# A change to a kernel

A Trainium2 kernel in raw Bass. Each change is traced through the code before it is run; then its result is given, and at the end why.

## The inputs

From the reference program:

~~~python
D_MODEL = 1024
BATCH = 1
SEQ = 512
DEPTH = 2
DEC_BATCH = 8
DEC_SEQ = 1
PAST_LEN = 1024
PAGE_SIZE = 128
N_EVEN = (DEPTH + 1) // 2
N_ODD = DEPTH // 2
A_WIDTH = D_MODEL // 2
DH_A = 128
H_A = A_WIDTH // DH_A
DK_B = 128
DV_B = 128
H_B = (D_MODEL // 2) // DK_B
PROJ_SPLITS = (A_WIDTH, 2 * A_WIDTH, 3 * A_WIDTH, 3 * A_WIDTH + H_B * DK_B,
               3 * A_WIDTH + 2 * H_B * DK_B, 3 * A_WIDTH + 2 * H_B * DK_B + H_B * DV_B)
N_PROJ = 3 * A_WIDTH + 2 * H_B * DK_B + 2 * H_B * DV_B
DILATED = ((128, 1), (512, 4), (2048, 16))
W_MAX = 2048
Q_BLOCK = 128
NUM_BUCKETS = 32
MAX_DISTANCE = 2048
HGRN_CHUNK = 64
POOL_WINDOWS = (2, 4, 8, 16)
POOL_GROUP = D_MODEL // 4
POOL_KEEP = 15
N_GROUPS = 4
EXPERTS_PER_GROUP = 8
N_EXPERTS = 32
TOP_K = 2
D_EXPERT = 512
MOE_BLOCK = 128
MOE_BLOCK_SMALL = 8
EPS = 1e-6
kernel_name = 'hybrid_dilated_hgrn2_pool_hmoe_step'
_drawn_inputs = setup_inputs
def setup_inputs(seed: int = 0) -> dict:
    key = jax.random.key(seed)
    ks = jax.random.split(key, 23)
    f32 = jnp.float32
    l_buf = min(W_MAX, PAST_LEN)
    def nrm(k, shape, scale):
        return jax.random.normal(k, shape, f32) * scale
    return {
        'x_prompt': nrm(ks[0], (BATCH, SEQ, D_MODEL), 1.0),
        'x_sample': nrm(ks[1], (DEC_BATCH, DEC_SEQ, D_MODEL), 1.0),
        'cache_win_k': nrm(ks[2], (N_EVEN, DEC_BATCH, l_buf, H_A, DH_A), 1.0),
        'cache_win_v': nrm(ks[3], (N_EVEN, DEC_BATCH, l_buf, H_A, DH_A), 1.0),
        'state_hgrn': nrm(ks[4], (N_EVEN, DEC_BATCH, H_B, DK_B, DV_B), 0.3),
        'state_pool': nrm(ks[5], (N_ODD, DEC_BATCH, POOL_KEEP, D_MODEL), 1.0),
        'rel_bias': nrm(ks[6], (NUM_BUCKETS, H_A), 0.5),
        'norm_mix': 1.0 + nrm(ks[7], (DEPTH, D_MODEL), 0.05),
        'norm_ffn': 1.0 + nrm(ks[8], (DEPTH, D_MODEL), 0.05),
        'norm_final': 1.0 + nrm(ks[9], (D_MODEL,), 0.05),
        'w_in': nrm(ks[10], (N_EVEN, D_MODEL, N_PROJ), D_MODEL ** -0.5),
        'w_out': nrm(ks[11], (N_EVEN, A_WIDTH + H_B * DV_B, D_MODEL), (A_WIDTH + H_B * DV_B) ** -0.5),
        'hgrn_lb': nrm(ks[12], (N_EVEN + 1, H_B * DK_B), 0.5),
        'hgrn_gnorm': 1.0 + nrm(ks[13], (N_EVEN, DV_B), 0.05),
        'pool_w': nrm(ks[14], (N_ODD, len(POOL_WINDOWS), POOL_GROUP, POOL_GROUP), POOL_GROUP ** -0.5),
        'pool_scale': 1.0 + nrm(ks[15], (N_ODD, D_MODEL), 0.05),
        'moe_wg_group': nrm(ks[16], (DEPTH, D_MODEL, N_GROUPS), D_MODEL ** -0.5),
        'moe_bg_group': nrm(ks[17], (DEPTH, N_GROUPS), 0.01),
        'moe_wg_exp': nrm(ks[18], (DEPTH, D_MODEL, N_EXPERTS), D_MODEL ** -0.5),
        'moe_bg_exp': nrm(ks[19], (DEPTH, N_EXPERTS), 0.01),
        'moe_w1': nrm(ks[20], (DEPTH, N_EXPERTS, D_MODEL, D_EXPERT), D_MODEL ** -0.5),
        'moe_w3': nrm(ks[21], (DEPTH, N_EXPERTS, D_MODEL, D_EXPERT), D_MODEL ** -0.5),
        'moe_w2': nrm(ks[22], (DEPTH, N_EXPERTS, D_EXPERT, D_MODEL), D_EXPERT ** -0.5),
    }
def setup_inputs(seed=0):
    import zlib
    import numpy as np
    out = dict(_drawn_inputs(seed))
    spreads = {}
    factors = {'moe_bg_group': 3.428, 'moe_bg_exp': 2.817}
    for name, (base, spread) in spreads.items():
        noise = np.random.default_rng([zlib.crc32(name.encode()), seed]).standard_normal(out[name].shape)
        drawn = base * np.exp(spread * noise) if base else spread * noise
        out[name] = __import__('jax').numpy.asarray(drawn.astype(out[name].dtype))
    for name, factor in factors.items():
        out[name] = (out[name] * factor).astype(out[name].dtype)
    return out
~~~

## The kernel

This version passes the check below. Parts that the changes do not touch are left out, as marked.

~~~python
from contextlib import ExitStack
import numpy as np
import concourse.bass as bass
from concourse import mybir
ALU = mybir.AluOpType
ACT = mybir.ActivationFunctionType
F32 = mybir.dt.float32
I32 = mybir.dt.int32
U32 = mybir.dt.uint32
AX = mybir.AxisListType
P = 128
D = 1024
KC = D // P
SEQ = 512
NT = SEQ // P
NB = 8
TILES = NT + 1
TOK = SEQ + NB
HEADS = 4
DH = 128
AW = HEADS * DH
NPROJ = 7 * AW
PAST = 1024
NG = 4
EPG = 8
NE = 32
FE = 512
FC = FE // P
CAP = 64
NOV = 2 * TOK // (CAP + 1)
SLOTS = (NE + NOV) * CAP
THR = (TOK + CAP - 1) // CAP
EPS = 1e-6
SCALE = DH ** -0.5
PIECE = 4096
RING = 6
NEG = -1e30
BRANCHES = ((128, 1), (512, 4), (2048, 16))
BUCKETS = 32
MAXD = 2048
WINDOWS = (2, 4, 8, 16)
KEEP = 15
LEVELS = (128, 64, 32, 16)
ROWW = 640
NDEC = 257
def rows_of(t):
    return P if t < NT else NB
def shape_constants():
    def bucket(d):
        big = 16 + np.floor(np.log(np.maximum(d, 1) / 16) / np.log(MAXD / 16) * 16).astype(np.int32)
        return np.where(d < 16, d, np.minimum(big, BUCKETS - 1))
    def columns(dist):
        dist = np.asarray(dist)
        ok = dist >= 0
        d = np.where(ok, dist, 0)
        mult = sum(((d % s == 0) & (d <= w) & ok).astype(np.int32) for w, s in BRANCHES)
        out = np.zeros((BUCKETS + 1, len(d)), np.float32)
        out[bucket(d), np.arange(len(d))] = mult > 0
        out[BUCKETS] = np.where(mult > 0, np.log(np.maximum(mult, 1)), NEG)
        return out
    prompt = columns(SEQ - 1 - np.arange(ROWW))
    p = np.arange(P)
    near = P - p
# ... lines 64 to 71 left out
    reset = np.broadcast_to((np.arange(SEQ) % P != 0).astype(np.float32), (P, SEQ))
    one = lambda a: np.broadcast_to(np.asarray(a, np.float32), (P, len(a)))
    valid = np.stack([(p < rows_of(k)) for k in range(TILES)], 1)
    square = np.concatenate([np.eye(P), np.ones((P, P)), s < t], 1)
    small = np.concatenate([one(np.arange(NE)), one(np.arange(NE) * CAP), one((np.arange(THR) + 1) * CAP), valid,
                            np.ones((P, NE))], 1)
    masks = np.concatenate(levels + [reset], 1)
    pool = np.zeros((P, 3, len(WINDOWS), P), np.float32)
    for g, w in enumerate(WINDOWS):
        own = ((s <= t) & (t - s < w)).astype(np.float32)
        before = (P + t - s < w).astype(np.float32)
        pool[:, 0, g] = own / np.minimum(w, t + 1) - np.eye(P)
        pool[:, 1, g] = own / w - np.eye(P)
        pool[:, 2, g] = before / w
    state = np.zeros((P, 2, len(WINDOWS), NB), np.float32)
    for g, w in enumerate(WINDOWS):
        for b in range(NB):
            state[b * KEEP + KEEP - (w - 1):(b + 1) * KEEP, 0, g, b] = 1 / w
            state[b, 1, g, b] = 1 / w - 1
    pools = np.concatenate([pool.reshape(P, -1), state.reshape(P, -1)], 1)
    return {k: np.ascontiguousarray(v, dtype=np.float32) for k, v in
            (("c_onehot", onehot), ("c_square", square), ("c_small", small), ("c_masks", masks), ("c_pool", pools))}
def build(nc, a, outs, consts):
    (y_prompt, y_sample, k_prompt, v_prompt, s_prompt, p_prompt, k_sample, v_sample, s_sample, p_sample) = outs
    slot_x = nc.dram_tensor("slot_x", (SLOTS, D), F32, kind="Internal").ap()
    slot_y = nc.dram_tensor("slot_y", (SLOTS, D), F32, kind="Internal").ap()
    bias_rows = nc.dram_tensor("bias_rows", (HEADS, P, ROWW), F32, kind="Internal").ap()
    with ExitStack() as ctx:
        ring = ctx.enter_context(nc.sbuf_tensor("ring", [P, RING, PIECE], F32))
        ARENA = 28600
        arena = ctx.enter_context(nc.sbuf_tensor("arena", [P, ARENA], F32))
        ps = ctx.enter_context(nc.psum_tensor("ps", [P, 8, 512], F32))
        def sem(name):
            return ctx.enter_context(nc.semaphore(name))
        def at(lo, *shape):
            n = int(np.prod(shape))
            assert lo + n <= ARENA, (lo, shape)
            v = arena[:, lo:lo + n]
            if len(shape) == 1:
                return v
            names = "abcd"[:len(shape)]
            return v.rearrange(f"p ({' '.join(names)}) -> p {' '.join(names)}",
                               **{k: s for k, s in zip(names, shape)})
        def wide(ap, shape, axis):
            return ap.unsqueeze(axis).broadcast_to(shape)
        hT = at(0, KC, TOK)
        catT = at(0, KC, TOK)
        qT = at(4160, HEADS, TOK)
        kT = at(6240, HEADS, TOK)
        vtok = at(8320, TILES, AW)
        qbT = at(10880, HEADS, TOK)
        fT = at(12960, HEADS, TOK)
        ib = at(15040, TILES, AW)
        gb = at(17600, TILES, AW)
        xin = [at(20160 + 1024 * i, D) for i in range(2)]
        hrow = at(22208, D)
        gain0 = at(23232, D)
        junk = at(24256, D)
        toep = at(20160, HEADS, SEQ)
        prob = [at(22208 + 512 * i, SEQ) for i in range(2)]
        probT = [at(23232 + 512 * i, NT, P) for i in range(2)]
        ktok = [at(24256 + 512 * i, AW) for i in range(2)]
        relx = at(25280, HEADS)
        relrep = at(25288, NB, HEADS)
        onehot = at(25320, ROWW + NDEC)
        brow = at(26220, ROWW)
        astat = at(26862, 96)
        keyT = [at(20160 + 1024 * i, 2 * HEADS, P) for i in range(2)]
        dscT = at(22208, 2, NB, HEADS)
        dlog = at(22272, NDEC)
# ... lines 142 to 157 left out
        smask = [at(24000 + 512 * i, 4, P) for i in range(2)]
        state = at(25024, HEADS, DH)
        sq = at(25536, HEADS, DH)
        gnb = at(26048, DH)
        ostage = at(26176, HEADS, DH)
        hstat = at(26688, 160)
        vonly = at(22208, AW)
        tmp_kv = at(22720, HEADS, DH)
        osq = at(23232, 32)
        osT = at(23264, HEADS, NB)
        gsT = at(23296, HEADS, NB)
        gncol = at(23328, 1)
        sstat = at(23332, 128)
        masks = at(26970, 4, P)
        reset = at(27482, SEQ)
        x = at(4160, TILES, D)
        hall = at(9280, TILES, D)
        xg = at(9280, D)
        yst = at(10304, D)
        gat = [at(9280 + 1024 * i, D) for i in range(4)]
        htile = at(14400, KC, P)
        wr = at(15424, 2, KC, NG + NE)
        rbias = at(16000, 2, NG + NE)
        xgT = at(16072, KC, 2 * CAP)
        sg = at(17096, FE)
        hact = at(17608, FE)
        hactT = at(26900, FC, 2 * CAP)
        gain = [at(18120 + 1024 * i, D) for i in range(2)]
        R = 20168
        lg = at(R, TILES, NG + NE)
        g8 = at(R + 180, TILES, 8)
# ... lines 189 to 205 left out
        dbase = at(R + 1669, NE)
        ovf = at(R + 1701, NOV)
        cmp = at(R + 1725, NE, THR)
        assert THR * NE <= 320 and NOV <= 24
        poolc = at(22216, 3, len(WINDOWS), P)
        poolstate = at(22216 + 1536, 2, len(WINDOWS), NB)
# ... lines 212 to 215 left out
        spare = at(26900, D)
        ecmp = at(2048, NOV, NE)
        C = 28000
        ident = at(C, P)
# ... lines 220 to 226 left out
        ones32 = small[:, 2 * NE + THR + TILES:]
        M = C + 384 + 3 * NE + THR + TILES
        ssq = at(M, TILES)
        rms = at(M + 5, TILES)
        gates = at(M + 10, TILES, 2)
        slotu = at(M + 20, TILES, 2).bitcast(U32)
        slotf = at(M + 30, TILES, 2)
        tables = [at(lo, NOV + 1).bitcast(I32) for lo in (M + 40, M + 85)]
        lbl = at(M + 65, 2, HEADS)
        lb = at(M + 73, HEADS)
        oml = at(M + 77, HEADS)
        lbs = at(M + 81, HEADS)
        assert M + 85 + NOV + 1 <= ARENA and NOV + 1 <= 25
        consts_in = sem("consts_in")
        masks_in = sem("masks_in")
        x_in = [sem(f"x_in{i}") for i in range(2)]
        gain_in = sem("gain_in")
        meansq = sem("meansq")
        root = sem("root")
        h_ready = sem("h_ready")
        h_turned = sem("h_turned")
        hT_ready = sem("hT_ready")
        w_in = [sem(f"w_in{i}") for i in range(7)]
        kv_in = [sem(f"kv_in{i}") for i in range(4)]
        kv_used = sem("kv_used")
        state_in = sem("state_in")
        wout_in = [sem(f"wout_in{i}") for i in range(2)]
        unit_done = sem("unit_done")
        unit_out = sem("unit_out")
        kt_turned = sem("kt_turned")
        ktok_ready = sem("ktok_ready")
# ... lines 258 to 261 left out
        brow_done = sem("brow_done")
        brow_ready = sem("brow_ready")
        brow_stored = sem("brow_stored")
        toep_in = sem("toep_in")
        logit_done = sem("logit_done")
        logit_ready = sem("logit_ready")
# ... lines 268 to 288 left out
        vs_stored = sem("vs_stored")
        zeros_ready = sem("zeros_ready")
        slots_cleared = sem("slots_cleared")
        lb_in = sem("lb_in")
        lb_exp = sem("lb_exp")
# ... lines 294 to 349 left out
        y_final = sem("y_final")
        wt_in = [sem(f"wt_in{i}") for i in range(RING)]
        w1_used = sem("w1_used")
        xg_in = sem("xg_in")
# ... lines 354 to 363 left out
        PAIRS = NE // 2
# ... lines 365 to 368 left out
        TURNED, COLUMNS, PRODUCTS, SILU, GATED, ACT_TURNED, ACT_COLUMNS, ROWS, OUT = range(1, 10)
        def over_count(j, step):
            return 9 * j + step
        FIRST = 14
        UNITS = [4, 8, 13, 17, 21, 26, 31]
        def piece_slot(half, j):
            return (FIRST + 2 * j + half) % RING
        w1v = ring[:, :, :].rearrange("p s (k f) -> p s k f", k=KC)
        w2v = ring[:, :, :].rearrange("p s (k d) -> p s k d", k=FC)
        kvv = ring[:, :, :].rearrange("p s (b w t c) -> p s b w t c", b=2, w=2, t=2)
        stv = ring[:, 11 % RING, :].rearrange("p (b h v) -> p b h v", b=NB, h=HEADS)
        xp = a["x_prompt"].rearrange("b (t p) d -> p (b t) d", p=P)
        xs = a["x_sample"].rearrange("b t d -> (b t) d")
        def x_rows(t):
            return xp[:, t, :] if t < NT else xs
        def gate_rows(name, layer, e):
            return a[name][layer, bass.ds(e, 1), :, :].rearrange("a (k p) f -> p (a k) f", p=P)
        def slot_rows(tensor, block):
            return tensor[bass.ds(block * CAP, CAP), :]
        def chained(eng, signal):
            n = [0]
            def link(instruction):
                n[0] += 1
                instruction.then_inc(signal, 1)
                eng.wait_ge(signal, n[0])
            return link
        block = ctx.enter_context(nc.Block())
        @block.sync
        def _(sp):
            for t in range(TILES):
                if t >= 2:
                    sp.wait_ge(h_ready, t - 1)
                sp.dma_start(xin[t % 2][0:rows_of(t)], x_rows(t)).then_inc(x_in[t % 2], 16)
                if t == 1:
                    for c in range(RING):
                        sp.dma_start(w1v[:, c], a["w_in"][0, :, c * AW:(c + 1) * AW].rearrange(
                            "(k p) f -> p k f", p=P)).then_inc(w_in[c], 16)
            sp.wait_ge(unit_done, UNITS[1 - 1])
            sp.dma_start(w1v[:, 0], a["w_in"][0, :, 6 * AW:7 * AW].rearrange(
                "(k p) f -> p k f", p=P)).then_inc(w_in[6], 16)
            for c in range(4):
                sp.wait_ge(unit_done, UNITS[c + 1])
                for b in range(2):
                    for w, name in enumerate(("cache_win_k", "cache_win_v")):
                        src = a[name][0, 2 * c + b].rearrange("r h d -> r (h d)")
                        dst = kvv[:, (7 + c) % RING, b, w]
                        for to, of in ((dst[:, 0, :], src[PAST - P:PAST, :]),
                                       (dst[0:96, 1, :], src[512:893:4, :]),
                                       (dst[96:P, 1, :], src[0:497:16, :])):
                            sp.dma_start(to, of).then_inc(kv_in[c], 16)
            sp.wait_ge(unit_done, UNITS[6 - 1])
            sp.dma_start(stv[:, :, :, :], a["state_hgrn"][0].rearrange("b h k v -> k b h v")).then_inc(state_in, 16)
            for c in range(2):
                if c == 0:
                    sp.wait_ge(unit_done, UNITS[7 - 1])
                else:
                    sp.wait_ge(kv_used, 1)
                sp.dma_start(w1v[:, (12 + c) % RING], a["w_out"][0, :, c * 512:(c + 1) * 512].rearrange(
                    "(k p) f -> p k f", p=P)).then_inc(wout_in[c], 16)
            def load(l, e, half, j, before):
                if before is not None:
                    sp.wait_ge((w1_used, h_done, y_done)[j], before)
                s = piece_slot(half, j)
                name = ("moe_w1", "moe_w3", "moe_w2")[j]
                sp.dma_start(w2v[:, s] if j == 2 else w1v[:, s], gate_rows(name, l, e)).then_inc(wt_in[s], 16)
            for l in range(2):
                for j in range(3):
# ... lines 436 to 446 left out
                sp.wait_ge(slots_ready, l + 1)
                n_over = sp.value_load(tables[l][0:1, NOV:NOV + 1], min_val=0, max_val=NOV)
                with sp.If(n_over > 0):
                    sp.wait_ge(y_done, PAIRS * (l + 1))
                    with sp.Fori(0, NOV) as j:
                        with sp.If(n_over > j):
                            e = sp.value_load(tables[l][0:1, bass.ds(j, 1)], min_val=0, max_val=NE - 1)
                            for k, name in enumerate(("moe_w1", "moe_w3", "moe_w2")):
                                s = piece_slot(0, k)
                                dst = w2v[:, s] if k == 2 else w1v[:, s]
                                sp.dma_start(dst, gate_rows(name, l, e)).then_inc(over_in[l], 16)
                            sp.wait_ge(over_step[l], over_count(j, ROWS))
                            sp.sem_inc(over_seen, 1)
                        with sp.Else():
                            sp.nop()
                    sp.nop()
                with sp.Else():
                    sp.nop()
                sp.nop()
        @block.gpsimd
        def _(pool):
            zero = gb[:, 0:2, :].rearrange("p a b -> p (a b)")
            nc.gpsimd.memset(zero, 0.0).then_inc(zeros_ready, 1)
            for l in range(2):
                pool.wait_ge(slots_ready, l + 1)
                if l == 0:
                    pool.wait_ge(slots_cleared, 32)
                for t in range(TILES):
                    for k in range(2):
                        n = rows_of(t)
                        pool.indirect_dma_start(
                            out=slot_x[:, :], out_offset=bass.IndirectOffsetOnAxis(ap=slotu[0:n, t, k:k + 1], axis=0),
                            in_=hall[0:n, t, :], in_offset=None).then_inc(scattered, 16)
                pool.wait_ge(y_all_stored[l], 1)
                for t in range(TILES):
                    for k in range(2):
                        n = rows_of(t)
                        g = TILES * l + t
                        if t >= 2:
                            pool.wait_ge(gat_used, g - 1)
                        pool.indirect_dma_start(
                            out=gat[2 * (t % 2) + k][0:n, :], out_offset=None, in_=slot_y[:, :],
                            in_offset=bass.IndirectOffsetOnAxis(ap=slotu[0:n, t, k:k + 1], axis=0),
                        ).then_inc(gathered[t % 2], 16)
        @block.scalar
        def _(act):
            link = chained(act, act_chain)
            act.dma_start(gain0, a["norm_mix"][0:1, :].partition_broadcast(P).rearrange("p a d -> p (a d)")).then_inc(gain_in, 16)
            act.dma_start(at(C, 384), consts["c_square"]).then_inc(consts_in, 16)
            act.dma_start(small, consts["c_small"]).then_inc(consts_in, 16)
            with nc.allow_non_contiguous_dma(reason="1024 words of the gates' lower bound, once"):
                for j in range(2):
                    act.dma_start(lbl[:, j, :], a["hgrn_lb"][j].rearrange("(h k) -> k h", k=P)).then_inc(lb_in, 16)
            act.dma_start(at(26970, 4 * P + SEQ), consts["c_masks"]).then_inc(masks_in, 16)
            act.dma_start(onehot[0:BUCKETS + 1], consts["c_onehot"]).then_inc(rel_in, 16)
            act.dma_start(relx[0:BUCKETS, :], a["rel_bias"]).then_inc(rel_in, 16)
            act.wait_ge(zeros_ready, 1)
            act.dma_start(slot_x.rearrange("(p j) d -> p j d", p=P),
                          wide(gb[:, 0:2, :].rearrange("p a b -> p (a b)"), [P, SLOTS // P, D], 1)).then_inc(slots_cleared, 16)
            act.dma_start(slot_y[NE * CAP:SLOTS, :].rearrange("(p j) d -> p j d", p=P),
                          wide(gb[:, 0:2, :].rearrange("p a b -> p (a b)"), [P, NOV * CAP // P, D], 1)).then_inc(slots_cleared, 16)
            def roots(t, m):
                act.wait_ge(meansq, m + 1)
                nc.scalar.activation(rms[0:rows_of(t), t:t + 1], ssq[0:rows_of(t), t:t + 1], ACT.Sqrt).then_inc(root, 1)
            for t in range(TILES):
                n = rows_of(t)
                roots(t, t)
                act.wait_ge(h_turned, t + 1)
                b = 2 * (t % 2)
                nc.scalar.activation(hT[:, :, t * P:t * P + n],
                                     ps[:, b:b + 2, :].rearrange("p b (k c) -> p (b k) c", k=4)[:, :, 0:n],
                                     ACT.Copy).then_inc(hT_ready, 1)
            unit = 0
            for c in range(7):
                if c in (0, 1, 3, 4):
                    dst = {0: qT, 1: kT, 3: qbT, 4: fT}[c]
                    fn = {0: ACT.Copy, 1: ACT.Copy, 3: ACT.Silu, 4: ACT.Sigmoid}[c]
                    for h in range(HEADS):
                        act.wait_ge(unit_done, unit + 1)
                        nc.scalar.activation(dst[:, h, 0:SEQ], ps[:, unit % 2, :], fn)
                        nc.scalar.activation(dst[:, h, SEQ:TOK], ps[:, 2 + unit % 2, 0:NB], fn).then_inc(unit_out, 1)
                        unit += 1
                else:
                    dst = {2: vtok, 5: ib, 6: gb}[c]
                    fn = ACT.Silu if c == 6 else ACT.Copy
                    if c == 6:
                        act.wait_ge(slots_cleared, 32)
                    for t in range(TILES):
                        n = rows_of(t)
                        act.wait_ge(unit_done, unit + 1)
                        nc.scalar.activation(dst[0:n, t, :], ps[0:n, unit % 2, :], fn).then_inc(unit_out, 1)
                        unit += 1
                if c == 2:
                    act.wait_ge(unit_out, unit)
                    act.dma_start(v_prompt.rearrange("a b (t p) h d -> p (a b t) (h d)", p=P), vtok[:, 0:NT, :]).then_inc(stored, 16)
                    act.dma_start(v_sample.rearrange("a b t h d -> (a b t) (h d)"), vtok[0:NB, NT, :]).then_inc(vs_stored, 16)
            for t in range(TILES):
                n = rows_of(t)
                act.wait_ge(kt_turned, t + 1)
                if t >= 2:
                    act.wait_ge(ktok_stored[t % 2], 16 * (t // 2))
                nc.scalar.activation(ktok[t % 2][0:n, :], ps[0:n, 4 + t % 2, :], ACT.Copy).then_inc(ktok_ready, 1)
                act.wait_ge(ktok_ready, t + 1)
                dst = (k_prompt.rearrange("a b (t p) h d -> p (a b t) (h d)", p=P)[:, t, :] if t < NT
                       else k_sample.rearrange("a b t h d -> (a b t) (h d)"))
                act.dma_start(dst, ktok[t % 2][0:n, :]).then_inc(ktok_stored[t % 2], 16)
            act.wait_ge(brow_ready, 1)
            act.dma_start(bias_rows, wide(brow[0:HEADS], [HEADS, P, ROWW], 1)).then_inc(brow_stored, 16)
            act.wait_ge(brow_stored, 16)
            act.dma_start(toep, bass.AP(bias_rows.tensor, P - 1, [[ROWW - 1, P], [P * ROWW, HEADS], [1, SEQ]])).then_inc(toep_in, 16)
            for n in range(HEADS * NT):
                i = n % NT
                w = (i + 1) * P
                act.wait_ge(logit_ready, n + 1)
                nc.scalar.activation(prob[n % 2][:, 0:w], prob[n % 2][:, 0:w], ACT.Exp,
                                     bias=astat[:, n:n + 1], accum_out=astat[:, 16 + n:17 + n]).then_inc(prob_ready, 1)
                act.wait_ge(prob_turned, n + 1)
                nc.scalar.activation(probT[n % 2][:, 0:i + 1, :],
                                     ps[:, 2 + n % 2, 0:w].rearrange("p (a b) -> p a b", b=P), ACT.Copy).then_inc(probT_ready, 1)
            for b in range(NB):
                act.wait_ge(key_turned, b + 1)
                if b == 0:
                    act.wait_ge(att_out, HEADS * NT)
                p2 = 2 * (b % 2)
                nc.scalar.activation(keyT[b % 2][:, :, :],
# ... lines 572 to 626 left out
            for t in range(TILES):
                act.dma_start(x[0:rows_of(t), t, :], x_rows(t)).then_inc(xres_in, 16)
            act.dma_start(gain[1], a["norm_ffn"][0:1, :].partition_broadcast(P).rearrange("p a d -> p (a d)")).then_inc(router_in, 16)
            for l in range(2):
# ... lines 631 to 633 left out
                act.dma_start(rbias[:, l, NG:], a["moe_bg_exp"][l:l + 1, :].partition_broadcast(P).rearrange("p a d -> p (a d)")).then_inc(router_in, 16)
            act.dma_start(at(22216, 1536 + 64), consts["c_pool"]).then_inc(pool_in, 16)
            act.dma_start(prev[0:NB * KEEP], a["state_pool"][0].rearrange("b r d -> (b r) d")).then_inc(pool_in, 16)
            act.dma_start(pscale, a["pool_scale"].partition_broadcast(P).rearrange("p a d -> p (a d)")).then_inc(pool_in, 16)
            act.dma_start(gain[0], a["norm_mix"][1:2, :].partition_broadcast(P).rearrange("p a d -> p (a d)")).then_inc(pool_in, 16)
            def experts(l):
                for t in range(TILES):
                    m = TILES * (1 if l == 0 else 3) + t
                    g = TILES * l + t
                    roots(t, m)
                    n = rows_of(t)
                    act.wait_ge(hn_turned, g + 1)
                    if g:
# ... lines 647 to 653 left out
                def load_rows(i):
                    act.dma_start(xg, slot_x[bass.ds(i * 2 * CAP, 2 * CAP), :]).then_inc(xg_in, 16)
                def pair(i, first, last):
                    if not last:
                        act.wait_ge(x_turned, PAIRS * l + i + 1)
                        load_rows(i + 1)
                    act.wait_ge(h_done, PAIRS * l + i + 1)
                    nc.scalar.activation(sg, ps[:, 2, :], ACT.Silu).then_inc(silu_ready, 1)
                    act.wait_ge(y_done, PAIRS * l + i + 1)
                    if not first:
                        act.wait_ge(y_stored, 16 * PAIRS * l + 16 * i)
                    nc.scalar.activation(yst, ps[:, 5:7, :].rearrange("p a b -> p (a b)"), ACT.Copy).then_inc(y_out, 1)
                    act.wait_ge(y_out, PAIRS * l + i + 1)
                    act.dma_start(slot_y[bass.ds(i * 2 * CAP, 2 * CAP), :], yst).then_inc(y_stored, 16)
                act.wait_ge(scattered, 16 * 2 * TILES * (l + 1))
                load_rows(0)
# ... lines 670 to 673 left out
                act.wait_ge(y_stored, 16 * PAIRS * (l + 1))
                n_over = act.value_load(tables[l][0:1, NOV:NOV + 1], min_val=0, max_val=NOV)
                with act.If(n_over > 0):
                    with act.Fori(0, NOV) as j:
                        with act.If(n_over > j):
                            act.dma_start(xg[0:CAP, :], slot_rows(slot_x, NE + j)).then_inc(over_in[l], 16)
                            act.wait_ge(over_step[l], over_count(j, PRODUCTS))
                            nc.scalar.activation(sg[0:CAP], ps[0:CAP, 2, :], ACT.Silu).then_inc(over_step[l], 1)
                            act.wait_ge(over_step[l], over_count(j, ROWS))
                            nc.scalar.activation(yst[0:CAP, :], ps[0:CAP, 5:7, :].rearrange("p a b -> p (a b)"),
                                                 ACT.Copy).then_inc(over_step[l], 1)
                            act.wait_ge(over_step[l], over_count(j, OUT))
                            act.dma_start(slot_rows(slot_y, NE + j), yst[0:CAP, :]).then_inc(over_stored[l], 16)
                            act.wait_ge(over_stored[l], 16 * j + 16)
                            act.sem_inc(over_seen, 1)
# ... lines 689 to 701 left out
            for t in range(TILES):
                n = rows_of(t)
                act.wait_ge(mix_done, t + 1)
                if t:
# ... lines 706 to 719 left out
            for t in range(TILES):
# ... lines 721 to 723 left out
                dst = y_prompt.rearrange("b (t p) d -> p (b t) d", p=P)[:, t, :] if t < NT else y_sample.rearrange("b t d -> (b t) d")
                act.dma_start(dst, x[0:rows_of(t), t, :]).then_inc(stored, 16)
            act.wait_ge(stored, 16 * (3 + TILES))
            act.wait_ge(vs_stored, 16)
# ... lines 728 to 732 left out
        def _(dve):
            link = chained(dve, dve_chain)
            V = nc.vector
            def norm(x_of, h_of, gain_of, count, before=None, after=None):
                def squares(t):
                    n = rows_of(t)
                    if before:
                        before(t)
                    link(V.tensor_tensor_reduce(junk_of[0][0:n], x_of(t), x_of(t), 1.0, 0.0, ALU.mult, ALU.add,
                                                ssq[0:n, t:t + 1]))
                    V.tensor_scalar(ssq[0:n, t:t + 1], ssq[0:n, t:t + 1], 1.0 / D, EPS, ALU.mult, ALU.add).then_inc(meansq, 1)
                def scaled(t):
                    n = rows_of(t)
                    dve.wait_ge(root, count + t + 1)
                    link(V.reciprocal(rms[0:n, t:t + 1], rms[0:n, t:t + 1]))
                    if after:
                        after(t)
                    return V.scalar_tensor_tensor(h_of(t), x_of(t), rms[0:n, t:t + 1], gain_of[0:n], ALU.mult, ALU.mult)
                return squares, scaled
            junk_of = [junk]
            squares, scaled = norm(
                lambda t: xin[t % 2][0:rows_of(t)], lambda t: hrow[0:rows_of(t)], gain0, 0,
                before=lambda t: dve.wait_ge(x_in[t % 2], 16 * (t // 2 + 1)),
                after=lambda t: dve.wait_ge(h_turned, t) if t else dve.wait_ge(gain_in, 16))
            squares(0)
            for t in range(TILES):
                if t + 1 < TILES:
                    if t + 1 < TILES:
                        squares(t + 1)
                scaled(t).then_inc(h_ready, 1)
            dve.wait_ge(rel_in, 32)
            V.memset(relx[BUCKETS:BUCKETS + 1, :], 1.0).then_inc(rel_ready, 1)
            dve.wait_ge(rel_ready, 1)
            V.tensor_copy(relrep[0:BUCKETS + 1], wide(relx[0:BUCKETS + 1, :], [BUCKETS + 1, NB, HEADS], 1)).then_inc(rel_ready, 1)
            dve.wait_ge(brow_done, 1)
            V.tensor_copy(brow[0:HEADS], ps[0:HEADS, 6:8, :].rearrange("p a b -> p (a b)")[:, 0:ROWW]).then_inc(brow_ready, 1)
            dve.wait_ge(lb_in, 32)
            link(V.tensor_tensor(lbs, lbl[:, 0, :], lbl[:, 1, :], ALU.max))
            V.tensor_tensor(lbl, lbl, wide(lbs, [P, 2, HEADS], 1), ALU.subtract).then_inc(lbl_ready, 1)
            def logits(n):
                h, i = n // NT, n % NT
                w = (i + 1) * P
                dve.wait_ge(logit_done, n + 1)
                if n >= 2:
                    dve.wait_ge(prob_turned, n - 1)
                if n == 0:
                    dve.wait_ge(toep_in, 16)
                link(V.scalar_tensor_tensor(prob[n % 2][:, 0:w], ps[:, n % 2, 0:w], SCALE, toep[:, h, SEQ - w:SEQ], ALU.mult, ALU.add))
                V.tensor_reduce(astat[:, n:n + 1], prob[n % 2][:, 0:w], AX.X, ALU.max, negate=True).then_inc(logit_ready, 1)
            def normed(n):
                w = (n % NT + 1) * P
                dve.wait_ge(prob_ready, n + 1)
                link(V.reciprocal(astat[:, 32 + n:33 + n], astat[:, 16 + n:17 + n]))
                V.tensor_scalar(prob[n % 2][:, 0:w], prob[n % 2][:, 0:w], astat[:, 32 + n:33 + n], None, ALU.mult).then_inc(prob_normed, 1)
            def out_heads(n):
                h, i = n // NT, n % NT
                dve.wait_ge(att_done, n + 1)
                V.tensor_copy(catT[:, h, i * P:(i + 1) * P], ps[:, 4 + n % 2, 0:P]).then_inc(att_out, 1)
# ... lines 791 to 820 left out
            dve.wait_ge(att_out, HEADS * NT + 1)
            dve.wait_ge(masks_in, 16)
            def blocks(ap, n):
                return ap.rearrange("p (b n) -> p b n", n=n)
# ... lines 825 to 834 left out
                def differ(n, at_):
                    V.tensor_tensor(blocks(ldif, n), blocks(lcum, n),
                                    blocks(lcum, n)[:, :, at_:at_ + 1].broadcast_to([P, SEQ // n, n]), ALU.subtract).then_inc(dif_ready, 1)
                def exped(step):
                    dve.wait_ge(exp_ready, 6 * h + step + 1)
# ... lines 840 to 878 left out
            for t in range(NT):
# ... lines 880 to 887 left out
                o_ = ib[:, t, :].rearrange("p (h v) -> p h v", h=HEADS)
                link(V.tensor_tensor(ostage, o_, wide(r_, [P, HEADS, DH], 2), ALU.mult))
                link(V.tensor_tensor(ostage, ostage, wide(gnb, [P, HEADS, DH], 1), ALU.mult))
                V.tensor_tensor(ostage.rearrange("p h v -> p (h v)"), ostage.rearrange("p h v -> p (h v)"), gb[:, t, :],
                                ALU.mult).then_inc(og_ready, 1)
            dve.wait_ge(state_in, 16)
# ... lines 894 to 926 left out
            for t in range(TILES):
                n = rows_of(t)
                dve.wait_ge(wo_done, 2 * (t + 1))
                if t == 0:
# ... lines 931 to 933 left out
            def experts(l):
                squares, scaled = norm(lambda t: x[0:rows_of(t), t, :], lambda t: hall[0:rows_of(t), t, :], gain[1],
                                       TILES * (1 if l == 0 else 3))
                junk_of[0] = spare
# ... lines 938 to 945 left out
                def logit(t):
                    n = rows_of(t)
                    dve.wait_ge(rlog_done, TILES * l + t + 1)
                    link(V.tensor_tensor(lg[0:n, t, :], ps[0:n, 4 + t % 2, 0:NG + NE], rbias[0:n, l, :], ALU.add))
# ... lines 950 to 962 left out
                link(V.tensor_copy(gsel.unsqueeze(2), gi8[:, :, 0:1]))
                link(V.tensor_tensor(g4, wide(iota[:, 0:NG], [P, TILES, NG], 1), wide(gsel, [P, TILES, NG], 2), ALU.is_equal))
                for t in range(TILES):
                    link(V.tensor_tensor(sel[:, t], lg[:, t, NG:].rearrange("p (g e) -> p g e", g=NG),
                                         wide(g4[:, t, :], [P, NG, EPG], 2), ALU.mult))
                for t in range(TILES):
                    link(V.tensor_reduce(e8[:, t, :], sel[:, t].rearrange("p g e -> p e g"), AX.X, ALU.add))
# ... lines 970 to 974 left out
                link(V.tensor_copy(eid, ei8[:, :, 0:2]))
                link(V.scalar_tensor_tensor(eid, wide(gsel, [P, TILES, 2], 2), float(EPG), eid, ALU.mult, ALU.add))
                for t in range(TILES):
                    link(V.tensor_tensor(oh[:, t], wide(iota, [P, 2, NE], 1), wide(eid[:, t, :], [P, 2, NE], 2), ALU.is_equal))
                link(V.tensor_tensor(mem, oh[:, :, 0, :], oh[:, :, 1, :], ALU.add))
                V.tensor_tensor(mem, mem, wide(valid, [P, TILES, NE], 2), ALU.mult).then_inc(mem_ready, 1)
                dve.wait_ge(gexp_ready, l + 1)
                link(V.tensor_reduce(gden, dexp[:, :, 0:NG], AX.X, ALU.add))
# ... lines 983 to 989 left out
                count = ps[:, 7, 0:NE]
                link(V.tensor_tensor(cmp, wide(count, [P, NE, THR], 2), wide(thr, [P, NE, THR], 1), ALU.is_gt))
                link(V.tensor_reduce(novx, cmp, AX.X, ALU.add))
                link(V.tensor_tensor_scan(ovend, ones32, novx, 0.0, ALU.mult, ALU.add))
                link(V.tensor_tensor(dbase, ovend, novx, ALU.subtract))
                link(V.tensor_scalar(dbase, dbase, float(CAP), float((NE - 1) * CAP), ALU.mult, ALU.add))
                link(V.tensor_tensor(dbase, dbase, ebase, ALU.subtract))
                link(V.tensor_scalar(over, rank, float(CAP), None, ALU.is_ge))
# ... lines 998 to 1007 left out
                link(V.tensor_copy(tables[l][:, 0:NOV], ovf))
                V.tensor_copy(tables[l][:, NOV:NOV + 1], ovend[:, NE - 1:NE]).then_inc(slots_ready, 1)
                def gated(i, first):
                    dve.wait_ge(silu_ready, PAIRS * l + i + 1)
                    if not first:
                        dve.wait_ge(hact_turned, PAIRS * l + i)
                    V.tensor_tensor(hact, sg, ps[:, 3, :], ALU.mult).then_inc(hact_ready, 1)
                    dve.wait_ge(hact_turned, PAIRS * l + i + 1)
                    if not first:
                        dve.wait_ge(y_done, PAIRS * l + i)
                    V.tensor_copy(hactT.rearrange("p k c -> p (k c)"), ps[:, 4, :]).then_inc(hactT_ready, 1)
                def columns(i, first):
                    dve.wait_ge(x_turned, PAIRS * l + i + 1)
                    if not first:
                        dve.wait_ge(h_done, PAIRS * l + i)
                    V.tensor_copy(xgT.rearrange("p k c -> p (k c)"), ps[:, 0:2, :].rearrange("p a b -> p (a b)")).then_inc(xT_ready, 1)
# ... lines 1024 to 1031 left out
                with dve.If(n_over > 0):
                    with dve.Fori(0, NOV) as j:
                        with dve.If(n_over > j):
                            dve.wait_ge(over_step[l], over_count(j, TURNED))
                            V.tensor_copy(xgT[:, :, 0:CAP], ps[:, 0, :].rearrange("p (k c) -> p k c", k=KC)).then_inc(over_step[l], 1)
                            dve.wait_ge(over_step[l], over_count(j, SILU))
                            V.tensor_tensor(hact[0:CAP], sg[0:CAP], ps[0:CAP, 3, :], ALU.mult).then_inc(over_step[l], 1)
                            dve.wait_ge(over_step[l], over_count(j, ACT_TURNED))
                            V.tensor_copy(hactT[:, :, 0:CAP], ps[:, 4, 0:FC * CAP].rearrange("p (k c) -> p k c", k=FC)).then_inc(over_step[l], 1)
                        with dve.Else():
                            dve.nop()
# ... lines 1043 to 1077 left out
        def _(pe):
            T = nc.tensor
            pe.wait_ge(consts_in, 32)
            for t in range(TILES):
                n = rows_of(t)
                pe.wait_ge(h_ready, t + 1)
                if t >= 2:
                    pe.wait_ge(hT_ready, t - 1)
# ... lines 1086 to 1094 left out
            for c in range(7):
                slot = c % RING
                pe.wait_ge(w_in[c], 16)
                for m in range(HEADS if c in (0, 1, 3, 4) else TILES):
                    if unit >= 2:
                        pe.wait_ge(unit_out, unit - 1)
                    for k in range(KC):
# ... lines 1102 to 1105 left out
                        else:
                            n = rows_of(m)
                            last = T.matmul(ps[0:n, unit % 2, :], hT[:, k, m * P:m * P + n], w1v[:, slot, k, :],
                                            start=(k == 0), stop=(k == KC - 1))
                    last.then_inc(unit_done, 1)
                    unit += 1
            units = unit
# ... lines 1113 to 1122 left out
            def scores(n):
                h, i = n // NT, n % NT
                if n >= 2:
                    pe.wait_ge(logit_ready, n - 1)
                T.matmul(ps[:, n % 2, 0:(i + 1) * P], qT[:, h, i * P:(i + 1) * P], kT[:, h, 0:(i + 1) * P],
                         start=True, stop=True).then_inc(logit_done, 1)
# ... lines 1129 to 1149 left out
            def key_scores(b):
                pe.wait_ge(keyT_ready, b + 1)
                for t in range(2):
                    for h in range(HEADS):
                        c = t * 32 + b * HEADS + h
                        last = T.matmul(ps[:, 4, c:c + 1], keyT[b % 2][:, HEADS * t + h, :], qT[:, h, SEQ + b:SEQ + b + 1],
                                        start=True, stop=True)
                last.then_inc(dscore_done if b == NB - 1 else dscore_part, 1)
# ... lines 1158 to 1254 left out
            def products(j, halves):
                for k in range(KC):
                    for half in halves:
                        r_ = slice(half * CAP, (half + 1) * CAP)
                        last = T.matmul(ps[r_, 2 + j, :], xgT[:, k, r_], w1v[:, piece_slot(half, j), k, :],
                                        start=(k == 0), stop=(k == KC - 1))
                return last
            def results(halves):
                for c in range(2):
                    for k in range(FC):
                        for half in halves:
                            r_ = slice(half * CAP, (half + 1) * CAP)
                            last = T.matmul(ps[r_, 5 + c, :], hactT[:, k, r_], w2v[:, piece_slot(half, 2), k, c * 512:(c + 1) * 512],
                                            start=(k == 0), stop=(k == FC - 1))
                return last
# ... lines 1270 to 1295 left out
                def turn(i, first):
                    pe.wait_ge(xg_in, 16 * PAIRS * l + 16 * i + 16)
                    if not first:
                        pe.wait_ge(xT_ready, PAIRS * l + i)
                    for k in range(KC):
                        last = T.transpose(ps[:, k // 4, (k % 4) * P:(k % 4 + 1) * P], xg[:, k * P:(k + 1) * P], ident)
                    last.then_inc(x_turned, 1)
# ... lines 1303 to 1384 left out
_INS = ["x_prompt", "x_sample", "cache_win_k", "cache_win_v", "state_hgrn", "state_pool", "rel_bias", "norm_mix",
        "norm_ffn", "norm_final", "w_in", "w_out", "hgrn_lb", "hgrn_gnorm", "pool_w", "pool_scale", "moe_wg_group",
        "moe_bg_group", "moe_wg_exp", "moe_bg_exp", "moe_w1", "moe_w3", "moe_w2"]
_OUTS = [(1, SEQ, D), (NB, 1, D), (1, 1, SEQ, HEADS, DH), (1, 1, SEQ, HEADS, DH), (1, 1, HEADS, DH, DH), (1, 1, KEEP, D),
         (1, NB, 1, HEADS, DH), (1, NB, 1, HEADS, DH), (1, NB, HEADS, DH, DH), (1, NB, 1, D)]
def kernel(**inputs):
# ... lines 1391 to 1395 left out
    arrays, a, consts = {}, {}, {}
    for name in _INS:
        v = _np.ascontiguousarray(inputs[name])
        arrays[f"in_{name}"] = v
        a[name] = nc.dram_tensor(f"in_{name}", v.shape, _mybir.dt.from_np(v.dtype), kind="ExternalInput").ap()
    for name, v in shape_constants().items():
        arrays[name] = v
        consts[name] = nc.dram_tensor(name, v.shape, _mybir.dt.from_np(v.dtype), kind="ExternalInput").ap()
    outs = [nc.dram_tensor(f"out_{i}", s, _mybir.dt.float32, kind="ExternalOutput").ap() for i, s in enumerate(_OUTS)]
# ... lines 1405 to 1408 left out
~~~

## The check

Each version is built for the chip and then run in the instruction-level simulator with its race detector on. The run must end, and the outputs must be finite and agree with the reference within bounds. A version can fail by a data race, a semaphore race, a deadlock, NaN or inf, wrong values, a read of memory that it has not written, or a refusal by the build. The simulator fills memory that was never written with NaN and refuses most reads of bytes that still belong to an earlier tile.

## Change 1, to the kernel above

~~~diff
--- before.py
+++ after.py
@@ -123,7 +123,7 @@
         fT = at(12960, HEADS, TOK)
         ib = at(15040, TILES, AW)
         gb = at(17600, TILES, AW)
-        xin = [at(20160 + 1024 * i, D) for i in range(2)]
+        xin = [at(4160 + 1024 * t, D) for t in range(TILES)]
         hrow = at(22208, D)
         gain0 = at(23232, D)
         junk = at(24256, D)
@@ -170,6 +170,7 @@
         sstat = at(23332, 128)
         masks = at(26970, 4, P)
         reset = at(27482, SEQ)
+        zero = at(26970, D)
         x = at(4160, TILES, D)
         hall = at(9280, TILES, D)
         xg = at(9280, D)
@@ -239,7 +240,7 @@
         assert M + 85 + NOV + 1 <= ARENA and NOV + 1 <= 25
         consts_in = sem("consts_in")
         masks_in = sem("masks_in")
-        x_in = [sem(f"x_in{i}") for i in range(2)]
+        x_in = [sem(f"x_in{i}") for i in range(TILES)]
         gain_in = sem("gain_in")
         meansq = sem("meansq")
         root = sem("root")
@@ -396,13 +397,10 @@
         @block.sync
         def _(sp):
             for t in range(TILES):
-                if t >= 2:
-                    sp.wait_ge(h_ready, t - 1)
-                sp.dma_start(xin[t % 2][0:rows_of(t)], x_rows(t)).then_inc(x_in[t % 2], 16)
-                if t == 1:
-                    for c in range(RING):
-                        sp.dma_start(w1v[:, c], a["w_in"][0, :, c * AW:(c + 1) * AW].rearrange(
-                            "(k p) f -> p k f", p=P)).then_inc(w_in[c], 16)
+                sp.dma_start(xin[t][0:rows_of(t)], x_rows(t)).then_inc(x_in[t], 16)
+            for c in range(RING):
+                sp.dma_start(w1v[:, c], a["w_in"][0, :, c * AW:(c + 1) * AW].rearrange(
+                    "(k p) f -> p k f", p=P)).then_inc(w_in[c], 16)
             sp.wait_ge(unit_done, UNITS[1 - 1])
             sp.dma_start(w1v[:, 0], a["w_in"][0, :, 6 * AW:7 * AW].rearrange(
                 "(k p) f -> p k f", p=P)).then_inc(w_in[6], 16)
@@ -465,12 +463,20 @@
                 sp.nop()
         @block.gpsimd
         def _(pool):
-            zero = gb[:, 0:2, :].rearrange("p a b -> p (a b)")
             nc.gpsimd.memset(zero, 0.0).then_inc(zeros_ready, 1)
+            pool.wait_ge(brow_ready, 1)
+            pool.dma_start(bias_rows, wide(brow[0:HEADS], [HEADS, P, ROWW], 1)).then_inc(brow_stored, 16)
+            pool.wait_ge(brow_stored, 16)
+            pool.dma_start(toep, bass.AP(bias_rows.tensor, P - 1, [[ROWW - 1, P], [P * ROWW, HEADS], [1, SEQ]])).then_inc(toep_in, 16)
+            pool.wait_ge(zeros_ready, 1)
+            pool.wait_ge(unit_done, UNITS[1])
+            for table, lo in ((slot_x, 0), (slot_y, NE * CAP)):
+                rows = table[lo:SLOTS, :].rearrange("(p j) d -> p j d", p=P)
+                pool.dma_start(rows, wide(zero, [P, rows.shape[1], D], 1)).then_inc(slots_cleared, 16)
+            pool.wait_ge(slots_cleared, 32)
+            pool.dma_start(at(26970, 4 * P + SEQ), consts["c_masks"]).then_inc(masks_in, 16)
             for l in range(2):
                 pool.wait_ge(slots_ready, l + 1)
-                if l == 0:
-                    pool.wait_ge(slots_cleared, 32)
                 for t in range(TILES):
                     for k in range(2):
                         n = rows_of(t)
@@ -497,14 +503,8 @@
             with nc.allow_non_contiguous_dma(reason="1024 words of the gates' lower bound, once"):
                 for j in range(2):
                     act.dma_start(lbl[:, j, :], a["hgrn_lb"][j].rearrange("(h k) -> k h", k=P)).then_inc(lb_in, 16)
-            act.dma_start(at(26970, 4 * P + SEQ), consts["c_masks"]).then_inc(masks_in, 16)
             act.dma_start(onehot[0:BUCKETS + 1], consts["c_onehot"]).then_inc(rel_in, 16)
             act.dma_start(relx[0:BUCKETS, :], a["rel_bias"]).then_inc(rel_in, 16)
-            act.wait_ge(zeros_ready, 1)
-            act.dma_start(slot_x.rearrange("(p j) d -> p j d", p=P),
-                          wide(gb[:, 0:2, :].rearrange("p a b -> p (a b)"), [P, SLOTS // P, D], 1)).then_inc(slots_cleared, 16)
-            act.dma_start(slot_y[NE * CAP:SLOTS, :].rearrange("(p j) d -> p j d", p=P),
-                          wide(gb[:, 0:2, :].rearrange("p a b -> p (a b)"), [P, NOV * CAP // P, D], 1)).then_inc(slots_cleared, 16)
             def roots(t, m):
                 act.wait_ge(meansq, m + 1)
                 nc.scalar.activation(rms[0:rows_of(t), t:t + 1], ssq[0:rows_of(t), t:t + 1], ACT.Sqrt).then_inc(root, 1)
@@ -529,8 +529,6 @@
                 else:
                     dst = {2: vtok, 5: ib, 6: gb}[c]
                     fn = ACT.Silu if c == 6 else ACT.Copy
-                    if c == 6:
-                        act.wait_ge(slots_cleared, 32)
                     for t in range(TILES):
                         n = rows_of(t)
                         act.wait_ge(unit_done, unit + 1)
@@ -550,10 +548,6 @@
                 dst = (k_prompt.rearrange("a b (t p) h d -> p (a b t) (h d)", p=P)[:, t, :] if t < NT
                        else k_sample.rearrange("a b t h d -> (a b t) (h d)"))
                 act.dma_start(dst, ktok[t % 2][0:n, :]).then_inc(ktok_stored[t % 2], 16)
-            act.wait_ge(brow_ready, 1)
-            act.dma_start(bias_rows, wide(brow[0:HEADS], [HEADS, P, ROWW], 1)).then_inc(brow_stored, 16)
-            act.wait_ge(brow_stored, 16)
-            act.dma_start(toep, bass.AP(bias_rows.tensor, P - 1, [[ROWW - 1, P], [P * ROWW, HEADS], [1, SEQ]])).then_inc(toep_in, 16)
             for n in range(HEADS * NT):
                 i = n % NT
                 w = (i + 1) * P
@@ -751,8 +745,8 @@
                 return squares, scaled
             junk_of = [junk]
             squares, scaled = norm(
-                lambda t: xin[t % 2][0:rows_of(t)], lambda t: hrow[0:rows_of(t)], gain0, 0,
-                before=lambda t: dve.wait_ge(x_in[t % 2], 16 * (t // 2 + 1)),
+                lambda t: xin[t][0:rows_of(t)], lambda t: hrow[0:rows_of(t)], gain0, 0,
+                before=lambda t: dve.wait_ge(x_in[t], 16),
                 after=lambda t: dve.wait_ge(h_turned, t) if t else dve.wait_ge(gain_in, 16))
             squares(0)
             for t in range(TILES):
~~~

### Trace

1. Hunks in order.
   - `xin` moves from two buffers at 20160 to five at `4160 + 1024 * t`.
   - `zero = at(26970, D)` is a new name over `masks`/`reset`.
   - `x_in` grows from 2 to 5 semaphores.
   - SP drops `wait_ge(h_ready, t - 1)`, and the ring loads follow all five x loads.
   - Pool: `zero` is no longer in `gb`. Pool gains the `bias_rows` store, the `toep` load, both table clears and the masks load; the `slots_cleared` wait moves ahead of them.
   - ACT loses those five DMAs and the waits `zeros_ready`, `slots_cleared` (c == 6), `brow_ready` and `brow_stored`.
   - DVE `norm` reads `xin[t]` after `x_in[t]` reaches 16.

2. New `xin` extents: t=0 is 4160..5184, t=2 is 6208..7232, t=4 is 8256..9280. `hT` takes 8*520 = 4160 words, 0..4160, so the copies that ACT makes into `hT` during the norm do not touch `xin`. The overlaps include `qT` 4160..6240, `kT` 6240..8320 and `vtok` 8320..10880.

3. Can ACT write `qT` while DVE still reads `xin`? The first `qT` write comes after the ACT loop over TILES, whose last trip has `act.wait_ge(h_turned, t + 1)` with t=4, so h_turned is 5. PE reaches that turn only past `pe.wait_ge(h_ready, t + 1)` with value 5, and the fifth `h_ready` sits on `scaled(4)`, DVE's last read of `xin`. The earlier `scaled` calls carry increments 1 to 4. Each square is linked, so its completion is waited for. All reads therefore precede the first overwrite. The later residual load into `x`, also at 4160, comes far after, on ACT.

4. Loads and counts. `x_in[t]` receives one 16 and is awaited at 16. Trip 0: `squares(0)` waits for x_in[0]. Trip 2 reads `xin[2]`, full rows. Trip 4 reads rows 0..8 only, which are the rows loaded. No buffer is used twice, so the dropped `h_ready` wait protected nothing that remains. No two DMAs share one of these semaphores.

5. SP ring loads write `ring`, not the arena, with a separate `w_in[c]` for each of six pieces; PE waits `w_in[c]` 16. The next SP wait is unit_done 4, as before. Three more semaphores are allocated. The Trainium skill gives 256 per core; the printed declarations, with their short lists, stay plausibly below, but some are left out and the total cannot be formed.

6. `zero` covers 26970..27994; `masks` is 26970..27482 and `reset` 27482..27994, the same extent exactly, ending below C = 28000. Neighbours below: `brow` 26220..26860 and `astat` 26862..26958, both clear of it. In the earlier code this extent was filled from the start, so it is not scratch in the printed early phases. The arena names at lines 142 to 157 are left out.

7. Pool order on `zero`: the memset increments `zeros_ready`; `pool.wait_ge(zeros_ready, 1)` precedes the clears; both clears add to `slots_cleared`; `wait_ge(slots_cleared, 32)` needs the full 16 of both; then the masks DMA overwrites. The Trainium skill says only the full completion count shows that a DMA has landed, and 32 is that full count. Write, read and overwrite are all ordered.

8. Clear shapes. NOV = 1040 // 65 = 16 and SLOTS = 48*64 = 3072. For `slot_x`, 3072/128 gives [128, 24, 1024]; for `slot_y` from 2048, 1024 rows give [128, 8, 1024]. `wide(zero, [P, rows.shape[1], D], 1)` matches both. Every destination element is named once; the repetition is in the source. All dtypes are F32, from SBUF to DRAM, and plain copies from the Pool queue are allowed. One descriptor per 4 KiB run gives 3072 for the larger clear, 48 KiB of 16-byte descriptors per side over a ring of 16 partitions with 16 KiB each.

9. Do other accesses to the tables still follow the clears? Pool's scatter comes after its own wait for 32. ACT reads `slot_x` after `act.wait_ge(scattered, ...)`, and those scatters were issued after the clears completed. The overflow store to `slot_y` rows from 2048 sits behind the same ACT wait. The lost ACT wait at c == 6 guarded `gb` against the clear's read; the clear no longer reads `gb`. Nothing relied on the old memset of tiles 0 and 1: ACT writes all 128 rows of both.

10. `brow` path. DVE's copy increments `brow_ready`; Pool waits 1, stores, waits brow_stored 16, then loads `toep` from `bias_rows`. `ostage` (26176..26688) overlaps `brow`, but DVE passes `toep_in` 16 at logits(0) before it reaches the HGRN work, and that load follows the completed store. The read of `brow` is therefore finished.

11. `toep` now lands earlier. It occupies 20160..22208, formerly `xin`, now empty until then; `gb` ends at 17600 + 2560 = 20160 and `hrow` starts at 22208. `keyT` comes later: ACT has `act.wait_ge(att_out, HEADS * NT)` before its first write. The transfer has 512 runs of 2 KiB with unit last step, and three dimensions.

12. Does the earlier `toep_in` let DVE run ahead of ACT's `ktok` copies? logits(0) writes `prob[0]` at 22208..22720 and `astat`; `ktok` is at 24256..25280, apart. It reads PSUM bank 0 after `logit_done`, while ACT reads banks 4 and 5 for `ktok`. The results in banks 4 and 5 that `out_heads` reads use `probT`, which ACT makes after its `ktok` loop. `prob[0]` lies over `hrow`, whose PE reads precede the scores on PE. The parts of PE's waits around the scores are left out, but no printed PE line depended on `toep_in`.

13. Is there a cycle? Pool waits for brow_ready, whose chain is DVE after the norm, `rel_in` (ACT DMAs issued at the start), then PE's `brow_done`. Pool then waits for unit_done 8, which PE reaches with SP loads and ACT evacuation. ACT no longer waits for Pool in that stretch. If PE forms `brow` only after the units, the wait for 8 is already met. `masks_in` is awaited by DVE only after attention, which needs only `toep`, issued earlier by Pool. The chain runs one way.

14. Masks load: `at(26970, 4 * P + SEQ)` is 1024 words, matching four 128-wide masks plus `reset`; `masks_in` still receives a single 16. The later reuses of this extent, `spare` and `hactT`, start in the experts, after DVE's masks wait.

15. The riskiest new access is the late masks DMA over `zero`, closed by `pool.wait_ge(slots_cleared, 32)`; next is `xin` beneath `qT`, closed by h_turned 5 behind h_ready 5. No fault remains on the printed lines; the leftover doubt is unseen arena names and PE waits. The forecast is a pass.

Verdict before the run: it passes the check (chance of passing: 88 in 100).

### Result

The version passed the check.

## Why change 1 passed

A near version failed with a data race:

~~~text
RaceCondition: Single-core race (core 0)
READ(arena) without proper synchronization with prior op WRITE(arena) which is Pool instruction #5, but this READ is only synchronized with Pool instructions through #4. The current op is SDMA packets on SWDGE queue 0 (qPoolDynamic) engines 0,1,2,3,4,5,6,7,8,9,10,11,12,13,14,15 (#2 on engine 0).
Prior Instruction I-332 :  PL Memset out=[dt.float32@arena_set+26970:[[28600, 128], [1, 1024]]] mode=Const constant=0  update:S[zeros_ready]++1
[cut]
~~~

From that version to this one:

~~~diff
--- before.py
+++ after.py
@@ -469,4 +469,5 @@
             pool.wait_ge(brow_stored, 16)
             pool.dma_start(toep, bass.AP(bias_rows.tensor, P - 1, [[ROWW - 1, P], [P * ROWW, HEADS], [1, SEQ]])).then_inc(toep_in, 16)
+            pool.wait_ge(zeros_ready, 1)
             pool.wait_ge(unit_done, UNITS[1])
             for table, lo in ((slot_x, 0), (slot_y, NE * CAP)):
~~~

The weakest point is `zero` on Pool: `nc.gpsimd.memset(zero, 0.0).then_inc(zeros_ready, 1)` is a compute instruction, while the clears that read `zero` are DMAs issued later on the same queue. Issue order does not show that the memset has finished. The Trainium skill's GPSIMD page states the rule: completion gates whatever waits on the instruction's semaphore and does not hold back the next Pool instruction.

`pool.wait_ge(zeros_ready, 1)` supplies that edge before both clears. The near version lacks only this line. Its message names the memset at `arena_set+26970` as Pool instruction #5, with the reading SWDGE DMA synchronized only through #4. That reader is likely the first clear, since the clears are the only printed DMAs that read `zero`. The other waits, on `brow_ready`, `brow_stored` and `unit_done`, count increments from other engines or from DMAs, and none of these was issued behind a wait on `zeros_ready`, so none proves the memset done.

The kernel before the change issued the clears from ACT behind `act.wait_ge(zeros_ready, 1)`; the move to Pool carries that wait along. The later masks load overwrites `zero` only after `pool.wait_ge(slots_cleared, 32)`, the full count of two DMAs. The five `xin` rows, 4160 to 9280, are overwritten only after ACT has passed `h_turned` 5, which follows `h_ready` 5.

On a chip. No chip run of this version is shown, and a pass in the simulator leaves that open.

The trace in hindsight. The forecast was right. Step 7 decided it: memset, `zeros_ready`, clears, `slots_cleared` 32, masks load; the near run confirms the first link. Step 15 names the masks load as riskiest, closed by `slots_cleared`; the run shown broke at `zeros_ready`, which step 7 had covered.

Step 1 is false in "the `slots_cleared` wait moves ahead of them": the wait follows the `bias_rows` store, the `toep` load and both clears, and precedes only the masks load and the layer loop. Step 7 has the right order.

Steps 5, 6 and 13 leaned on left-out lines for the semaphore total, the arena names and where PE forms `brow`. The pass settles these for the simulator.

To carry over. When DMAs that read a memset buffer move onto the queue of the engine that does the memset, check that a wait that covers the memset's completion, or an explicit drain, stands between them. Then check that a later reuse of the buffer is ordered after those DMAs, as here by a wait for their full count.
